# A change to a kernel

A Trainium2 kernel in Tile. Each change is traced through the code before it is run; then its result is given, and at the end why.

## The inputs

From the reference program:

~~~python
D_MODEL = 1024
BATCH = 1
SEQ = 1024
DEPTH = 1
DEC_BATCH = 8
DEC_SEQ = 1
PAST_LEN = 512
PAGE_SIZE = 128
D_MIX = D_MODEL
HEAD_DIM = 64
D_NSA = D_MIX // 2
N_HEADS = D_NSA // HEAD_DIM
N_KV = 2
GROUP = N_HEADS // N_KV
D_KV = 2 * N_KV * HEAD_DIM
CMP_BLOCK = 64
N_SELECT = 16
WINDOW = 512
Q_BLOCK = 64
D_POOL = D_MIX // 4
POOL_WINDOWS = (2, 4, 8, 16)
N_POOL_GROUPS = 4
POOL_GROUP_DIM = D_POOL // N_POOL_GROUPS
POOL_MAX = 16
D_GMLP = D_MIX - D_NSA - D_POOL
N_GMLP_GROUPS = 4
GMLP_GROUP_DIM = D_GMLP // N_GMLP_GROUPS
CHUNK = 128
D_IN = 2 * D_NSA + 3 * D_KV + 3 * N_HEADS + 2 * D_POOL + 3 * D_GMLP
EPS = 1e-6
NEG_INF = -1e30
SEL_FORCED = 1e4
SEL_INVALID = -1e4
kernel_name = 'hymba_nsa_pool_gmlp_step'
_first_inputs = setup_inputs
_narrow_inputs = setup_inputs
~~~

The reference program's inputs, by name, type and shape:

~~~text
x_prompt: float32 [1, 1024, 1024]
x_sample: float32 [8, 1, 1024]
cache_kv_cmp: float32 [1, 40, 128, 2, 2, 64]
cache_kv_sel: float32 [1, 40, 128, 2, 2, 64]
cache_kv_win: float32 [1, 8, 512, 2, 2, 64]
state_pool: float32 [1, 8, 15, 256]
page_table: int32 [8, 4]
norm_pre: float32 [1, 1024]
w_in: float32 [1, 1024, 3096]
cmp_pe: float32 [1, 2, 64, 64]
cmp_w1: float32 [1, 2, 64, 64]
cmp_w2: float32 [1, 2, 64, 64]
pool_w: float32 [1, 4, 64, 64]
pool_scale: float32 [1, 256]
gmlp_norm: float32 [1, 256]
gmlp_ws: float32 [1, 4, 128, 128]
gmlp_bs: float32 [1, 4, 128]
w_out: float32 [1, 1024, 1024]
norm_post: float32 [1, 1024]
~~~

## The kernel

This version passes the check below. Parts that the changes do not touch are left out, as marked.

~~~python
from contextlib import ExitStack
from inspect import isgeneratorfunction
import numpy as np
import concourse.bass as bass
import concourse.tile as tile
from concourse import mybir
from concourse._compat import with_exitstack
F32 = mybir.dt.float32
F16 = mybir.dt.float16
I32 = mybir.dt.int32
AF = mybir.ActivationFunctionType
ALU = mybir.AluOpType
AX = mybir.AxisListType
NT = 1032
CH = 344
# ... lines 16 to 18 left out
(G_KSK, G_KWK, G_KSV, G_KWV, G_Q, G_KCK, G_KCV, G_ZC0, G_U0, G_ZC1, G_U1,
 G_PIN0, G_ZB0, G_PIN1, G_ZB1, G_V0, G_ZA) = (0, 1, 2, 3, 4, 8, 9, 10, 11, 12, 13, 14, 15, 16, 17, 18, 19)
CP = {}
CT = {}
CE = {}
CD = {}
def _lay(table, items):
    o = 0
    for name, n in items:
        table[name] = (o, n)
        o += n
    return o
NCT = _lay(CT, [("ts", 1024), ("tw", 640)])
NCP = _lay(CP, [("tc", 128), ("mc", 128), ("sl", 8), ("bm", 8),
                ("cnt", 32), ("qsc", 4)])
# ... lines 34 to 40 stand in the diff
    nc = tc.nc
    V, S, G, Y = nc.vector, nc.scalar, nc.gpsimd, nc.sync
    PS = bass.MemoryType.PSUM
    fp = ctx.enter_context(tc.tile_pool(name="fp", bufs=2, space=PS))
    sp = ctx.enter_context(tc.tile_pool(name="sp", bufs=2, space=PS))
    op = ctx.enter_context(tc.tile_pool(name="op", bufs=2, space=PS))
    C = tc.alloc_tile_pool(name="C", bufs=1, side="left")
    W = tc.alloc_tile_pool(name="W", bufs=1, side="left")
    X = tc.alloc_tile_pool(name="X", bufs=1, side="left")
    RW = tc.alloc_tile_pool(name="RW", bufs=1, side="right")
    D = tc.alloc_tile_pool(name="D", bufs=1, side="right")
    ctx.enter_context(tc.manual_schedule())
    def mm(out, l, r, st, en):
        nc.tensor.matmul(out, lhsT=l, rhs=r, start=st, stop=en)
# ... lines 55 to 83 left out
    live = [0]
    now = [0.0]
    pool = [0.0]
    def later(us):
        pool[0] = max(pool[0], now[0]) + us
        return pool[0]
    def until(t):
        while now[0] < t:
            yield
# ... lines 93 to 119 left out
    cpt = C.tile([128, NCP], F32, name="cpt")
    ctt = C.tile([128, NCT], F32, name="ctt")
    cdt = C.tile([128, NCD], F32, name="cdt")
    bstt = C.tile([128, 256], F32, name="bstt")
    gnb = D.tile([128, 256], F32, name="gnb")
# ... lines 125 to 127 left out
    kl = [C.tile([128, NT], F16, name=f"kl{b}") for b in range(2)]
    vn = [C.tile([128, 18, 128], F16, name=f"vn{b}") for b in range(2)]
    mxg = C.tile([128, 2, 2, NT], F16, name="mxg")
    vnh = C.tile([128, 2, 8, 256], F16, tag="mxp", name="vnh")
# ... lines 132 to 144 left out
    one1 = C.tile([128, 128], F32, name="one1")
    oda = C.tile([128, 64], F32, name="oda")
    psc2 = C.tile([128, 2], F32, name="psc2")
    R = X.tile([128, NT], F32, name="R")
    xh = [X.tile([128, NT], F16, name=f"xh{k}") for k in range(8)]
    xl = [X.tile([128, NT], F16, name=f"xl{k}") for k in range(8)]
    cet = D.tile([128, NCE], F32, name="cet")
    ssq = D.tile([128, 8], F32, name="ssq")
    nhalf32 = D.tile([128, 32], F32, name="nhalf32")
    pett = D.tile([128, 128], F32, name="pett")
# ... lines 155 to 159 left out
    ptt = D.tile([1, 32], I32, name="ptt")
    knw = [D.tile([128, 2, 8], F16, name=f"knw{b}") for b in range(2)]
    igd = D.tile([128, 2], F32, name="igd")
    def ccp(name):
        o, n = CP[name]
        return cpt[:, o:o + n]
    def ccd(name):
        o, n = CD[name]
        return cdt[:, o:o + n]
    def cce(name):
        o, n = CE[name]
        return cet[:, o:o + n]
    def t32(name, shape=None, dt=F32):
        return W.tile(shape or [128, NT], dt, tag="t32", name=name, bufs=5)
    pet = pett.rearrange("p (r c) -> p r c", r=2)
    bst = bstt.rearrange("p (f i) -> p f i", f=2)
    w1b = [swl[:, :, 0:128], swl[:, :, 128:256]]
    w2k = swl[:, :, 256:512]
    w2v = swl[:, :, 512:576]
# ... lines 179 to 191 stand in the diff
    def split_w(gi):
        raw = raws.pop(gi)
        if gi == "vg":
            ws = D.tile([128, 2, 8, 152], F16, tag="vs", name="wsvg", bufs=1)
            parts = ((raw[0], 0, 128), (raw[1], 128, 152))
# ... lines 197 to 202 stand in the diff
                later(3.8)
                G.tensor_scalar(r, r, 64.0, None, ALU.mult)
                G.tensor_tensor(ws[:, 1, :, a:b], r, ws[:, 0, :, a:b], ALU.subtract)
            else:
                V.scalar_tensor_tensor(ws[:, 1, :, a:b], r, 64.0, ws[:, 0, :, a:b], ALU.mult, ALU.subtract)
        wsp[gi] = ws
    def hilo(hi, lo, src):
        S.activation(hi, src, AF.Copy)
        V.tensor_tensor(lo, src, hi, ALU.subtract)
    xraw = {}
    def load_x(k):
        xraw[k] = t32(f"xr{k}")
        Y.dma_start(xraw[k], A["xT"][k])
    def split_x(k):
        x = xraw[k]
        g = ccd("gpre")[:, k:k + 1]
        S.activation(xh[k], x, AF.Copy, scale=g)
        V.scalar_tensor_tensor(xl[k], x, g, xh[k], ALU.mult, ALU.subtract)
    def sq_x(k):
# ... lines 222 to 230 stand in the diff
        if n not in pgv:
            pgv[n] = Y.value_load(ptt[0:1, n:n + 1], min_val=0, max_val=39)
        return bass.ds(pgv[n], 1)
    draw = {}
    def load_cmp(b):
        t = D.tile([128, 2, 512], F32, tag="draw", name=f"cr{b}", bufs=2)
        for j in range(4):
            Y.dma_start(t[:, :, j * 128:(j + 1) * 128],
                        A["ccmp"][page(b, j)].rearrange("o p (r c) -> (o p) r c", r=2))
        draw["c", b] = t
    def load_kv(kv, b):
        t = D.tile([128, 2, 512], F32, tag="draw", name=f"{kv}r{b}", bufs=2)
        for j in range(4):
            Y.dma_start(t[:, 0, j * 128:(j + 1) * 128],
                        A["csel" + kv][page(b, j)].rearrange("o p c -> (o p) c"))
        Y.dma_start(t[:, 1], A["cwin" + kv][b])
        draw[kv, b] = t
    dloads = [("c", b) for b in range(8)] + [("k", b) for b in range(8)] + [("v", b) for b in range(8)]
    def nxt_load():
        if dloads:
            kind, b = dloads.pop(0)
            if kind == "c":
                load_cmp(b)
            else:
                load_kv(kind, b)
    def dhl(name):
        return D.tile([128, 2, 1024], F16, tag="dhl", name=name, bufs=2)
    def small_w():
        for o, n, dst in ((0, 832, swl), (832, 256, wpl)):
            r = D.tile([128, n], F32, tag="draw", name=f"swr{o}", bufs=2)
            Y.dma_start(r, A["sw"][:, o:o + n])
            S.activation(dst[:, 0], r, AF.Copy, scale=64.0)
            V.scalar_tensor_tensor(dst[:, 1], r, 64.0, dst[:, 0], ALU.mult, ALU.subtract)
        r2 = D.tile([128, 4, 128], F32, tag="draw", name="swr2", bufs=2)
        Y.dma_start(r2, A["sw"][:, 1088:1600].rearrange("p (g i) -> p g i", g=4))
        V.tensor_tensor(r2, r2, cce("tril").unsqueeze(1).to_broadcast([128, 4, 128]), ALU.mult)
        r2f = r2.rearrange("p g i -> p (g i)")
        S.activation(wst[:, 0], r2f, AF.Copy, scale=64.0)
        V.scalar_tensor_tensor(wst[:, 1], r2f, 64.0, wst[:, 0], ALU.mult, ALU.subtract)
# ... lines 270 to 285 stand in the diff
        c0 = c * CH
        mm(ps, ws[:, 0, k], xh[k][:, c0:c0 + CH], st, False)
        mm(ps, ws[:, 0, k], xl[k][:, c0:c0 + CH], False, False)
# ... lines 289 to 325 stand in the diff
    ssd = D.tile([8, 1], F32, name="ssd")
    rsd = D.tile([8, 1], F32, name="rsd")
    V.tensor_scalar(ssq, pq[:, 0:8], 1.0 / 1024, EPS, ALU.mult, ALU.add)
# ... lines 329 to 346 stand in the diff
    V.tensor_scalar(psc2, ccd("psc"), 1.0 / 128, None, ALU.mult)
    def evac(t, ps, c, scale):
        c0 = c * CH
        V.scalar_tensor_tensor(t[:, c0:c0 + CH], ps, scale, R[:, c0:c0 + CH], ALU.mult, ALU.mult)
    def post_k(b, t):
        G.dma_start(A[("o_ks", "o_kw")[b]][0], t)
        kh = t32(f"kh{b}", [128, NT], F16)
        S.activation(kh, t, AF.Copy)
        V.tensor_tensor(kl[b], t, kh, ALU.subtract)
        for d in range(2):
            for k in range(2):
                G.dma_start(ka[b][d * 64:d * 64 + 64, k], kh[k * 64:k * 64 + 64, 0:1024])
        V.tensor_copy(knw[b][:, 0], kh[:, 1024:NT])
        V.tensor_copy(knw[b][:, 1], kl[b][:, 1024:NT])
    def post_v(b, t):
        G.dma_start(A[("o_ks", "o_kw")[b]][1], t)
        vh = D.tile([128, 2, 1152], F16, tag="vs", name=f"vh{b}", bufs=1)
        G.memset(vh[:, :, NT:1152], 0.0)
        hilo(vh[:, 0, :NT], vh[:, 1, :NT], t)
        Y.dma_start_transpose(out=vn[b], in_=vh.rearrange("p a c -> p (a c)"))
    def post_q(g, t):
        tv = t[:, 0:1024].rearrange("p (i c) -> p i c", c=128)
        for k in range(2):
            a = k * 64
            S.activation(qa[a:a + 64, :, 2 * g + k], tv[a:a + 64], AF.Copy)
        V.tensor_copy(qd32[:, g], t[:, 1024:NT])
        for k in range(2):
            a, b = k * 64, 64 - k * 64
            V.tensor_tensor(qa[b:b + 64, :, 2 * g + k], tv[a:a + 64], qa[a:a + 64, :, 2 * g + k], ALU.subtract)
    for gg, b in ((g0, 0), (g1, 1)):
# ... lines 377 to 380 left out
    order = [G_KSV, G_KWV, G_V0, "vg", G_Q, G_Q + 1, G_Q + 2, G_Q + 3, G_KCK, G_KCV,
             G_ZA, G_ZA + 1, G_ZA + 2, G_ZA + 3,
# ... lines 383 to 385 left out
    def prefetch(gi):
        if gi in nxt:
            split_w(nxt[gi])
        if gi in nx2:
            load_w(nx2[gi])
    def tgroup(gi, scale, post, pre=None):
# ... lines 392 to 394 left out
        prefetch(gi)
        ws = wsp[gi]
        t = t32(f"t{gi}")
        for c in range(3):
            if c == 0 and pre is not None:
                evac(t, pre, c, scale)
                continue
            ps = fp.tile([128, 512], F32, tag="f", name=f"ps{gi}_{c}")[:, :CH]
            for k in range(8):
                t_mms(ps, ws, c, k, k == 0, k == 7)
            def done(c=c, ps=ps):
                evac(t, ps, c, scale)
# ... lines 407 to 409 left out
    def compress(jobs, nm, fin):
        ps = sp.tile([128, 1024], F32, tag="s", name=f"cps{nm}")
        for q, (r, hl, c0, dst) in enumerate(jobs):
            o = ps[:, q * 512:q * 512 + 512]
            mm(o, w1b[r][:, 0], hl[:, 0, c0:c0 + 512], True, False)
            mm(o, w1b[r][:, 0], hl[:, 1, c0:c0 + 512], False, False)
            mm(o, w1b[r][:, 1], hl[:, 0, c0:c0 + 512], False, True)
        def done():
            th = D.tile([128, 1024], F32, tag="th", name=f"th{nm}", bufs=1)
            S.activation(th, ps, AF.Tanh, scale=1.0 / 128)
            V.scalar_tensor_tensor(th, th, 1.0, ps, ALU.add, ALU.mult)
            for q, (r, hl, c0, dst) in enumerate(jobs):
                V.tensor_reduce(dst, th[:, q * 512:q * 512 + 512].rearrange("p (n c) -> p n c", c=64), AX.X, ALU.add)
            hold[fin] = 1
        return 1.3, done
    chl = {}
    def add_pe(b):
        x = draw["c", b]
        for r in range(2):
            xv = x[:, r].rearrange("p (n c) -> p n c", c=64)
            G.tensor_tensor(xv, xv, pet[:, r].unsqueeze(1).to_broadcast([128, 8, 64]), ALU.add)
# ... lines 431 to 437 stand in the diff
        add_pe(0)
        add_pe(1)
        prep("c", 0)
        yield 0, None
        for b in range(8):
            if b < 6:
                add_pe(b + 2)
            if b < 7:
                prep("c", b + 1)
            hl = chl.pop(("c", b))
            yield compress([(r, hl, r * 512, ms[:, r, b * 8:b * 8 + 8]) for r in range(2)], f"d{b}", f"cd{b}")
    kchl = {}
    def post_kc(r, t):
        G.dma_start(A["o_kc"][r], t)
        x = t32(f"xk{r}", [128, 1024])
        V.tensor_tensor(x.rearrange("p (n c) -> p n c", c=64), t[:, 0:1024].rearrange("p (n c) -> p n c", c=64),
                        pet[:, r].unsqueeze(1).to_broadcast([128, 16, 64]), ALU.add)
        hl = t32(f"kch{r}", [128, 2, 1024], F16)
        hilo(hl[:, 0], hl[:, 1], x)
        kchl[r] = hl
    def prompt_cmp():
        for r in range(2):
            yield compress([(r, kchl[r], h * 512, mp[:, r, h * 8:h * 8 + 8]) for h in range(2)], f"p{r}", f"cp{r}")
        need("cp0", "cp1")
        mph = D.tile([128, 2, 2, 16], F16, name="mph")
        for r in range(2):
            S.activation(mph[:, r, 0], mp[:, r], AF.Copy, scale=2.0 ** -7)
            V.scalar_tensor_tensor(mph[:, r, 1], mp[:, r], 2.0 ** -7, mph[:, r, 0], ALU.mult, ALU.subtract)
        mv = D.tile([128, 2, 4, 2, 16], F16, name="mv")
        V.memset(mv, 0.0)
        for k in range(2):
            for h in range(2):
                V.tensor_copy(mv[k * 64:k * 64 + 64, h, :, k],
                              mph[k * 64:k * 64 + 64, 1, h].unsqueeze(1).to_broadcast([64, 4, 16]))
# ... lines 472 to 484 left out
        def done():
            kf = kca.rearrange("p h k n -> p h (k n)")
            S.activation(kf[:, 0], ps[:, 0:32], AF.Copy, scale=2.0 ** -12)
            V.memset(kf[:, 1], 0.0)
            for k in range(2):
                r, c = slice(k * 64, k * 64 + 64), slice(k * 16, k * 16 + 16)
                V.scalar_tensor_tensor(kf[r, 1, c], ps[r, c], 2.0 ** -12, kf[r, 0, c], ALU.mult, ALU.subtract)
            vc = D.tile([128, 64], F32, name="vc")
            S.activation(vc, o2, AF.Copy, scale=2.0 ** -12)
            vb = t32("vb", [128, 8, 64])
            V.tensor_tensor(vb, vc.unsqueeze(1).to_broadcast([128, 8, 64]),
                            ccp("bm").unsqueeze(2).to_broadcast([128, 8, 64]), ALU.mult)
            hilo(vbd[:, 0], vbd[:, 1], vb.rearrange("p s d -> p (s d)"))
            hold["kvc"] = 1
        yield 0.35, done
    def cmp_attn(bt):
        yield from wait("kvc", "invg")
# ... lines 502 to 511 left out
        def done():
# ... lines 513 to 517 left out
            m = W.tile([128, 32], F32, tag="cm", name=f"cm{bt}", bufs=1)
            m3 = m.rearrange("p (i s) -> p i s", s=8)
            mb = m.unsqueeze(2).to_broadcast([128, 32, 16])
            V.tensor_tensor(t, ps.rearrange("p (i s n) -> p i s n", s=8, n=16),
                            tab.unsqueeze(2).to_broadcast(B4), ALU.add)
            yield
            V.tensor_reduce(m, tf, AX.X, ALU.max)
            V.tensor_tensor(tf, tf, mb, ALU.subtract)
            tq = t.rearrange("p i s n -> p i (s n)")
            V.tensor_tensor(t, t, ccp("sl").unsqueeze(1).unsqueeze(3).to_broadcast(B4), ALU.mult)
            S.activation(tq, tq, AF.Exp)
            yield
            V.tensor_tensor(t, t, mk.unsqueeze(2).to_broadcast(B4), ALU.mult)
# ... lines 531 to 535 left out
            hl = t32(f"chl{bt}", [128, 2, 512], F16)
            tt = t.rearrange("p i s n -> p (i s n)")
            S.activation(hl[:, 0], tt, AF.Copy)
            yield
            V.tensor_tensor(hl[:, 1], tt, hl[:, 0], ALU.subtract)
            Y.dma_start_transpose(out=pct[:, bt * 8:bt * 8 + 8], in_=hl.rearrange("p h c -> p (h c)"))
            hold[f"pct{bt}"] = 1
            grab(-2)
        yield 1.7, done
    def dec_q():
        V.memset(qd, 0.0)
        for k in range(2):
            a = k * 64
            src = qd32[a:a + 64].rearrange("p g b -> p b g")
            V.tensor_copy(qd[a:a + 64, 0, :, k * 4:k * 4 + 4], src)
            V.tensor_tensor(qd[a:a + 64, 1, :, k * 4:k * 4 + 4], src, qd[a:a + 64, 0, :, k * 4:k * 4 + 4],
                            ALU.subtract)
    qdf = [qd[:, h].rearrange("p b h -> p (b h)") for h in range(2)]
    def dec_gates():
# ... lines 555 to 562 stand in the diff
        for k in range(8):
            mm(ps[0:64, 0:24], xdr[:, 0, k], ws[:, 0, k, 128:152], k == 0, False)
            mm(ps[0:64, 0:24], xdr[:, 1, k], ws[:, 0, k, 128:152], False, False)
            mm(ps[0:64, 0:24], xdr[:, 0, k], ws[:, 1, k, 128:152], False, k == 7)
        def done():
            gt = D.tile([64, 8, 3], F32, name="gt")
            gs = D.tile([64, 3], F32, name="gs")
            rr = D.tile([64, 8], F32, name="rr")
            rc = D.tile([64, 1], F32, name="rc")
            V.tensor_tensor(rr, R[0:64, 1024:NT], cce("oneh")[0:64], ALU.mult)
            V.tensor_reduce(rc, rr, AX.X, ALU.add)
            V.tensor_scalar(rc, rc, -1.0 / 64, None, ALU.mult)
            V.tensor_tensor(gt, ps[0:64, 0:24].rearrange("p (s j) -> p s j", j=3),
                            cce("gsel")[0:64].rearrange("p (s j) -> p s j", j=3), ALU.mult)
            V.tensor_reduce(gs, gt.rearrange("p s j -> p j s"), AX.X, ALU.add)
            S.activation(gs, gs, AF.Exp, scale=rc)
# ... lines 579 to 584 left out
    def dec_k():
        st = sp.tile([128, 2, 8, 4, 16], F32, tag="s", name="st")
        for b in range(8):
# ... lines 588 to 591 left out
            hl = chl.pop(("k", b))
            for br in range(2):
                for j in range(4):
                    c0 = br * 512 + j * 128
                    mm(st[:, br, b, j], hl[:, 0, c0:c0 + 128], qd[:, :, b], True, False)
                    mm(st[:, br, b, j, 0:8], hl[:, 1, c0:c0 + 128], qd[:, 0, b], False, True)
            def done(b=b):
                both = D.tile([128, 2, 4, 16, 8], F32, tag="th", name="stl", bufs=1)
                lo, sts = both[:, 0], both[:, 1]
                for br in range(2):
                    lb = lo[:, :, br * 8:br * 8 + 8].rearrange("p j b h -> p b j h")
                    S.activation(lb, st[:, br, :, :, 8:16], AF.Copy)
# ... lines 604 to 607 left out
    def dec_soft():
        prep("v", 0)
        mdh = D.tile([128, 2, 2, 64], F16, name="mdh")
        for r in range(2):
            S.activation(mdh[:, r, 0], ms[:, r], AF.Copy, scale=2.0 ** -7)
            V.scalar_tensor_tensor(mdh[:, r, 1], ms[:, r], 2.0 ** -7, mdh[:, r, 0], ALU.mult, ALU.subtract)
        mdd = D.tile([128, 2, 2, 64], F16, name="mdd")
        for h in range(2):
            V.tensor_copy(mdd[:, h], mdh[:, 1, h].unsqueeze(1).to_broadcast([128, 2, 64]))
# ... lines 617 to 629 left out
        def done_a():
            S.activation(kcd[:, 0], ps[:, 0:64], AF.Copy, scale=2.0 ** -12)
            V.scalar_tensor_tensor(kcd[:, 1], ps[:, 0:64], 2.0 ** -12, kcd[:, 0], ALU.mult, ALU.subtract)
            S.activation(vcd[:, 0], ps[:, 64:192], AF.Copy, scale=2.0 ** -12)
            V.scalar_tensor_tensor(vcd[:, 1], ps[:, 64:192], 2.0 ** -12, vcd[:, 0], ALU.mult, ALU.subtract)
# ... lines 635 to 638 left out
        s2 = sp.tile([128, 1024], F32, tag="s", name="s2")
        for br in range(2):
            o = s2[br * 64:br * 64 + 64, 512:520]
# ... lines 642 to 644 left out
        for j in range(4):
            nc.tensor.transpose(s2[:, j * 128:j * 128 + 128], sts[:, j].rearrange("p b h -> p (b h)"), cce("ident"))
        def done_b():
            pd = D.tile([128, 640], F32, tag="th", name="pd", bufs=1)
            V.tensor_tensor_reduce(pd[:, 0:520], s2[:, 0:520], cce("td"), cce("nsl"), 3e38, ALU.add, ALU.min,
                                   sm[:, 0:1])
            S.activation(pd[:, 0:520], pd[:, 0:520], AF.Exp, bias=sm[:, 0:1], scale=-1.0, accum_out=sm[:, 1:2])
# ... lines 652 to 656 left out
            S.activation(ph[:, 0, 0:520], pd[:, 0:520], AF.Copy, scale=sm[:, 1:2])
            yield
            V.scalar_tensor_tensor(ph[:, 1, 0:520], pd[:, 0:520], sm[:, 1:2], ph[:, 0, 0:520],
                                   ALU.mult, ALU.subtract)
            ptd = D.tile([128, 10, 128], F16, name="ptd")
            Y.dma_start_transpose(out=ptd, in_=ph.rearrange("p h c -> p (h c)"))
# ... lines 663 to 669 left out
        def done_c():
# ... lines 671 to 673 left out
            S.activation(pc, pc, AF.Exp, bias=sm[0:64, 2:3], scale=-1.0, accum_out=sm[0:64, 3:4])
# ... lines 675 to 678 left out
            S.activation(pch[:, 0], pc, AF.Copy, scale=sm[0:64, 3:4])
            V.scalar_tensor_tensor(pch[:, 1], pc, sm[0:64, 3:4], pch[:, 0], ALU.mult, ALU.subtract)
            pcd = D.tile([128, 1, 64], F16, name="pcd")
            Y.dma_start_transpose(out=pcd, in_=pch.rearrange("p h c -> p (h c)"))
            hold["pcd"] = pcd
        yield 0.15, done_c
    def dec_v():
# ... lines 686 to 688 left out
        for b in range(8):
            if b < 7:
                prep("v", b + 1)
            hl = chl.pop(("v", b))
            if b == 0:
# ... lines 694 to 697 left out
                p2 = pcd[:, 0]
                mm(od[:, 0], vcd[:, 0], p2, False, False)
                mm(od[:, 0], vcd[0:64, 1], p2[0:64], False, False)
            for br in range(2):
                for j in range(4):
# ... lines 703 to 705 left out
                    mm(od[:, :, b * 8:b * 8 + 8], hl[:, 0, c0:c0 + 128], ptd[:, j:j + 6:5, q0:q0 + 8], False, False)
                    mm(od[:, 0, b * 8:b * 8 + 8], hl[:, 1, c0:c0 + 128], ptd[:, j, q0:q0 + 8], False, en)
            def done():
                t = D.tile([128, 64], F32, name="odt")
                S.activation(t, od[:, 1], AF.Copy)
                V.tensor_tensor(oda, od[:, 0], t, ALU.add)
            yield 0.45, (done if b == 7 else None)
    def n_mms(ps, ws, i, c0, n):
        for k in range(8):
            a, l = xh[k][:, i * 128:i * 128 + 128], xl[k][:, i * 128:i * 128 + 128]
            mm(ps, a, ws[:, 0, k, c0:c0 + n], k == 0, False)
            mm(ps, l, ws[:, 0, k, c0:c0 + n], False, False)
            mm(ps, a, ws[:, 1, k, c0:c0 + n], False, k == 7)
    def d_mms(ps, ws, c0):
        for k in range(8):
            w0, w1 = ws[:, 0, k, c0:c0 + 128], ws[:, 1, k, c0:c0 + 128]
            mm(ps, w0, xh[k][:, 1024:NT], k == 0, False)
            mm(ps, w0, xl[k][:, 1024:NT], False, False)
            mm(ps, w1, xh[k][:, 1024:NT], False, k == 7)
    yza_t = {}
    def vgroup():
        big = C.tile([128, 2, 8, 256], F32, tag="yza", name="vbig")
        yza_t["v"] = big
        v32 = big[:, 0]
        ws = wsp[G_V0]
        for h in range(2):
            ps = fp.tile([128, 4, 128], F32, tag="f", name=f"v0ps{h}")
            for t4 in range(4):
                n_mms(ps[:, t4], ws, h * 4 + t4, 0, 128)
            def done_0(h=h, ps=ps):
                S.activation(v32[:, h * 4:h * 4 + 4, 0:128], ps, AF.Copy, scale=1.0 / 64)
            yield 5.4, done_0
            prefetch((G_V0, "vg")[h])
        wg = wsp["vg"]
        ps = fp.tile([128, 512], F32, tag="f", name="vdps")
        d_mms(ps[:, 0:8], ws, 0)
        d_mms(ps[:, 8:16], wg, 0)
        def done_d(ps=ps):
            V.scalar_tensor_tensor(vnd, ps[:, 0:16].rearrange("p (f b) -> p f b", f=2), 1.0 / 64,
                                   R[:, 1024:NT].unsqueeze(1).to_broadcast([128, 2, 8]), ALU.mult, ALU.mult)
# ... lines 746 to 754 left out
        def done_s(ps=ps):
            vf = vnd.rearrange("p f b -> p (f b)")
            V.tensor_scalar(sqd, ps[:, 0:16], 1.0 / 64, EPS, ALU.mult, ALU.add)
            G.tensor_tensor(sqd, sqd, nhalf32[:, 0:16], ALU.pow)
# ... lines 759 to 763 left out
            G.dma_start(A["o_gvs"], vnd)
        yield 0.1, done_s
        for i0, n in ((0, 3), (3, 3), (6, 2)):
# ... lines 767 to 770 left out
            def done_1(i0=i0, n=n, pv=pv):
                S.activation(v32[:, i0:i0 + n, 128:256], pv[:, :, 0:128], AF.Copy, scale=1.0 / 64)
                for t in range(n):
                    S.activation(invg[:, i0 + t].rearrange("p s j -> p (s j)"), pv[:, t, 128:152], AF.Exp,
                                 scale=rsn[:, i0 + t:i0 + t + 1])
                if i0 == 6:
                    V.tensor_scalar(invg, invg, 1.0, 2.0 ** -10, ALU.add, ALU.mult)
                    hold["invg"] = 1
                    return vnorm()
            yield 1.6 * n, done_1
    def vnorm():
        big = yza_t.pop("v")
        v32, sq = big[:, 0], big[:, 1]
        S.activation(sq, v32, AF.Square)
        yield
        ss = D.tile([128, 8, 4], F32, name="vss")
        V.tensor_reduce(ss, sq.rearrange("p t (g c) -> p (t g) c", c=64), AX.X, ALU.add)
        r2 = D.tile([128, 8], F32, name="vr2")
        V.tensor_tensor(r2, rst, rst, ALU.mult)
        V.tensor_tensor(ss, ss, r2.unsqueeze(2).to_broadcast([128, 8, 4]), ALU.mult)
# ... lines 791 to 807 stand in the diff
        if c == 0:
            need("vn")
            yza_t["z"] = C.tile([128, 8, 512], F32, tag="yza", name="yza")
        yza = yza_t["z"]
        ws = wsp[G_ZA + c]
        def half(h):
            ps = fp.tile([128, 4, 128], F32, tag="f", name=f"zps{c}{h}")
            for t4 in range(4):
                n_mms(ps[:, t4], ws, h * 4 + t4, 0, 128)
                if t4 == 1:
                    yield 2.7, None
            def done():
                for t4 in range(4):
                    i = h * 4 + t4
                    S.activation(yza[:, i, c * 128:c * 128 + 128], ps[:, t4], AF.Tanh, scale=rsh[:, i:i + 1])
# ... lines 823 to 825 left out
        yield from half(1)
        ps = fp.tile([128, 512], F32, tag="f", name=f"zdps{c}")
        d_mms(ps[:, 0:8], ws, 0)
        def done_d():
            zt = C.tile([128, 2, 8], F32, tag="zt", name=f"zt{c}", bufs=2)
            V.scalar_tensor_tensor(zt[:, 0], ps[:, 0:8], 1.0 / 64, R[:, 1024:NT], ALU.mult, ALU.mult)
            S.activation(zt[:, 1], zt[:, 0], AF.Tanh, scale=0.5)
# ... lines 833 to 836 left out
        yield from half(0)
    def dec_mix():
# ... lines 839 to 845 left out
        hilo(md[:, 0], md[:, 1], t)
        yield 0, None
    def post_silu(nm):
        def f(t):
# ... lines 850 to 853 left out
            S.activation(y, t, AF.Tanh, scale=0.5)
# ... lines 855 to 857 left out
            else:
                G.tensor_scalar(y, y, 1.0, None, ALU.add)
                G.tensor_tensor(y, y, t, ALU.mult)
                yield from until(later(4.0))
# ... lines 862 to 865 left out
    def post_u(f2):
        def f(t):
            while f"zc{f2}" not in hold:
                yield
            G.tensor_tensor(t, t, hold.pop(f"zc{f2}"), ALU.mult)
            grab(-1)
            yield from until(later(2.3))
            hold[f"w{f2}"] = t
        return f
    def gmlp(f2):
        yield from wait("vn", f"w{f2}")
# ... lines 877 to 880 left out
        def fin():
            V.tensor_scalar(yc[:, 1024:NT], vnd[:, f2], ccd("ws0")[:, f2:f2 + 1], ccd("bs0")[:, f2:f2 + 1],
                            ALU.mult, ALU.add)
            G.tensor_tensor(yc, yc, hold.pop(f"w{f2}"), ALU.mult)
            grab(-1)
            yield from until(later(2.3))
            yield
            S.activation(mxg[:, f2, 0], yc, AF.Copy)
            G.tensor_tensor(mxg[:, f2, 1], yc, mxg[:, f2, 0], ALU.subtract)
            grab(-1)
            yield from until(later(3.3))
            hold[f"mxg{f2}"] = 1
        for h in range(2):
            ps = fp.tile([128, 4, 128], F32, tag="f", name=f"gp{f2}{h}")
            for n4 in range(4):
                n = h * 4 + n4
                for g2 in range(2):
                    g = f2 * 2 + g2
                    o = ps[g2 * 64:g2 * 64 + 64, n4]
                    l0, l1 = vnh[:, 0, n, g * 64:g * 64 + 64], vnh[:, 1, n, g * 64:g * 64 + 64]
# ... lines 901 to 904 left out
            def done(h=h, ps=ps):
                y4 = yc[:, h * 512:h * 512 + 512].rearrange("p (n i) -> p n i", i=128)
                V.scalar_tensor_tensor(y4, ps, 1.0 / 64, bst[:, f2].unsqueeze(1).to_broadcast([128, 4, 128]),
# ... lines 908 to 911 left out
    def post_pin(f2):
        def f(t):
# ... lines 914 to 916 left out
            if "mx" not in hold:
                hold["mx"] = C.tile([128, 2, 2, NT], F16, tag="mxp", name="mxp")
            hl = hold["mx"][:, f2]
            dsh = W.tile([128, 8, 16], F32, tag="dsh", name=f"dsh{f2}", bufs=1)
            Y.dma_start(dsh[:, :, 0:15], A["stT"][f2])
            G.dma_start(A["o_pp"][f2], t[:, 1009:1024])
            for h in range(2):
# ... lines 924 to 928 left out
                if h == 0:
                    G.memset(ab[:, :, 0:16], 0.0)
                    G.tensor_copy(a[:, 16:17], t[:, 0:1])
                    G.tensor_tensor(a[:, 17:528], t[:, 1:512], t[:, 0:511], ALU.add)
                else:
                    G.tensor_tensor(a[:, 2:528], t[:, 498:1024], t[:, 497:1023], ALU.add)
                if f2 == 0:
                    G.tensor_tensor(b[64:128, 16:528], a[64:128, 16:528], a[64:128, 14:526], ALU.add)
                else:
                    l4, l8 = (16, 16) if h == 0 else (4, 8)
                    G.tensor_tensor(b[:, l4:528], a[:, l4:528], a[:, l4 - 2:526], ALU.add)
                    G.tensor_tensor(a[:, l8:528], b[:, l8:528], b[:, l8 - 4:524], ALU.add)
                    G.tensor_tensor(b[64:128, 16:528], a[64:128, 16:528], a[64:128, 8:520], ALU.add)
                yield from until(later(4.8 if f2 else 2.4))
                df = a[:, 16:528]
                c = slice(h * 512, h * 512 + 512)
                for k in range(2):
# ... lines 946 to 949 left out
                    if h == 0:
                        n0 = 16
                        V.tensor_tensor(df[r, 0:16], src[r, 16:32], ccp("cnt")[r, f2 * 16:f2 * 16 + 16], ALU.mult)
                        V.tensor_tensor(df[r, 0:16], df[r, 0:16], t[r, 0:16], ALU.subtract)
                    V.scalar_tensor_tensor(df[r, n0:], src[r, 16 + n0:528], 1.0 / w, t[r, h * 512 + n0:h * 512 + 512],
                                           ALU.mult, ALU.subtract)
                S.activation(hl[:, 0, c], df, AF.Copy)
                if h == 1:
                    dd = W.tile([128, 2, 8], F32, tag="sd", name=f"sd{f2}", bufs=1)
                    V.tensor_copy(dsh[:, :, 15], t[:, 1024:NT])
                    G.dma_start(A["o_ps"][f2], dsh[:, :, 1:16])
                    for k in range(2):
# ... lines 962 to 964 left out
                        V.scalar_tensor_tensor(dd[r, 1], dd[r, 0], 1.0 / w, t[r, 1024:NT], ALU.mult, ALU.subtract)
                    S.activation(hl[:, 0, 1024:NT], dd[:, 1], AF.Copy)
                yield
                G.tensor_tensor(hl[:, 1, c], df, hl[:, 0, c], ALU.subtract)
                tend = later(1.2)
                grab(-1)
            V.tensor_tensor(hl[:, 1, 1024:NT], dd[:, 1], hl[:, 0, 1024:NT], ALU.subtract)
            grab(-1)
            hold["pin"] = 0
            yield from until(tend)
            hold[f"dh{f2}"] = 1
        return f
    def poolmm(f2):
        yield from wait(f"dh{f2}", f"zb{f2}")
        mxp = hold["mx"]
        hl = mxp[:, f2]
        y = hold.pop(f"zb{f2}")
        w = wpl[:, :, f2 * 128:f2 * 128 + 128]
        def fin():
            S.activation(mxp[:, f2, 0], y, AF.Copy)
            G.tensor_tensor(mxp[:, f2, 1], y, mxp[:, f2, 0], ALU.subtract)
            grab(-1)
            yield from until(later(3.3))
            hold[f"mxp{f2}"] = 1
        for c in range(3):
            ps = fp.tile([128, 512], F32, tag="f", name=f"pp{f2}{c}")[:, :CH]
            c0 = c * CH
            mm(ps, w[:, 0], hl[:, 0, c0:c0 + CH], True, False)
            mm(ps, w[:, 0], hl[:, 1, c0:c0 + CH], False, False)
            mm(ps, w[:, 1], hl[:, 0, c0:c0 + CH], False, True)
            def done(c=c, c0=c0, ps=ps):
                V.scalar_tensor_tensor(y[:, c0:c0 + CH], ps, psc2[:, f2:f2 + 1], y[:, c0:c0 + CH],
# ... lines 997 to 1000 left out
    qs = ccp("qsc")
    def weave(main, side, per):
        owed = 0.0
        while True:
            c = chunk(main)
            if c is None:
                return
            bg_step()
            owed += c
            while side and owed >= per:
                owed -= per
                if chunk(side[0]) is None:
                    side.pop(0)
                    continue
# ... lines 1015 to 1020 stand in the diff
    weave(vgroup(), side, PARAM["p0"])
    side.append(dec_gates())
    for g in range(4):
        weave(group_q(g), side, PARAM["p1"])
    flush()
    dec_q()
    side += [dec_k(), dec_soft()]
    weave(tgroup(G_KCK, 1.0 / 64, lambda t: post_kc(0, t)), side, PARAM["p2"])
    weave(tgroup(G_KCV, 1.0 / 64, lambda t: post_kc(1, t)), side, PARAM["p2"])
    side += [prompt_cmp(), dec_v()]
    Y.dma_start(ctt, A["ct"])
    for c in range(4):
        weave(zagroup(c), side, PARAM["p3"])
# ... lines 1034 to 1037 left out
    AT = tc.alloc_tile_pool(name="AT", bufs=1, side="right", reuse_waits="tile")
    outp = {}
    live[0] = 0
# ... lines 1041 to 1044 left out
    def qk(u):
        i, s0, nh = u
        nt = i + 1 + min(i + 1, 5)
        P = AT.tile([128, nh, nt * 128], F32, tag="P", name=f"P{i}_{s0}", bufs=2)
        sm = AT.tile([128, nh, 4], F32, tag="sm", name=f"sm{i}_{s0}", bufs=4)
        for h in range(nh):
# ... lines 1051 to 1055 left out
            banks = []
            for br, n, o in spans(i):
                T = n * 128
# ... lines 1059 to 1068 left out
                banks.append((ps, z))
            for (br, n, o), (ps, z) in zip(spans(i), banks):
                T = n * 128
# ... lines 1072 to 1075 left out
                S.activation(p, p, AF.Exp, bias=sm[:, h, br:br + 1], scale=-1.0, accum_out=sm[:, h, 2 + br:3 + br])
        return P, sm
    def norm_a(u, P, sm):
# ... lines 1079 to 1082 left out
        H = AT.tile([128, 2, nh, nt * 128], F16, tag="H", name=f"H{i}_{s0}", bufs=2)
        for h in range(nh):
            for br, n, o in spans(i):
                c = slice(o * 128, (o + n) * 128)
                S.activation(H[:, 0, h, c], P[:, h, c], AF.Copy, scale=sm[:, h, 2 + br:3 + br])
        return H
    def norm_b(u, P, sm, H):
        i, s0, nh = u
        nt = i + 1 + min(i + 1, 5)
        for h in range(nh):
            for br, n, o in spans(i):
                c = slice(o * 128, (o + n) * 128)
                V.scalar_tensor_tensor(H[:, 1, h, c], P[:, h, c], sm[:, h, 2 + br:3 + br], H[:, 0, h, c],
                                       ALU.mult, ALU.subtract)
        pt = AT.tile([128, 2 * nh * nt, 128], F16, tag="T", name=f"T{i}_{s0}", bufs=3)
        Y.dma_start_transpose(out=pt, in_=H.rearrange("p a h c -> p (a h c)"))
        return pt
    obank = {}
    def pv(u, pt):
# ... lines 1102 to 1106 left out
        for h in range(nh):
# ... lines 1108 to 1111 left out
            for br, n, off in spans(i):
                for j in range(n):
                    kt = i + 1 - n + j
                    q = h * nt + off + j
                    mm(o, pt[:, q], vn[br][:, kt:kt + 10:9, c], first, False)
                    first = False
                    mm(o[:, 0:64], pt[:, nh * nt + q], vn[br][:, kt, c], False, False)
# ... lines 1119 to 1126 left out
    def combine(i, h):
        ob = obank.pop((i, h)).rearrange("p (s h d) -> p s h d", h=2, d=64)
        c = slice(h * 256, h * 256 + 256)
        t = AT.tile([128, 4, 64], F32, tag="mt", name=f"mt{i}_{h}", bufs=1)
        S.activation(t, ob[:, :, 1], AF.Copy, scale=rsc[:, i:i + 1])
# ... lines 1132 to 1134 left out
        if h == 0:
            hold["mh"] = AT.tile([128, 2, 512], F16, tag="mh", name=f"mh{i}", bufs=1)
        hl = hold["mh"]
        S.activation(hl[:, 0, c], tf, AF.Copy)
        yield
        V.tensor_tensor(hl[:, 1, c], tf, hl[:, 0, c], ALU.subtract)
        if h == 1:
            Y.dma_start_transpose(out=qa[:, i], in_=hl.rearrange("p a c -> p (a c)"))
# ... lines 1143 to 1145 left out
    def open_out():
        X.release()
        outp["O"] = tc.alloc_tile_pool(name="O", bufs=1, side="left", reuse_waits="tile")
# ... lines 1149 to 1157 left out
    def load_wo(q, pool=None):
        f = forder[q]
        if pool is None:
            wor[f] = RW.tile([128, 1024], F32, tag="raw", name=f"wor{f}", bufs=1)
# ... lines 1162 to 1164 left out
        later(1.5)
        wot[f] = now[0] + 5.0
        G.dma_start(wor[f], A["wo"][f])
    def split_wo():
        todo = list(range(1, 8))
        def more():
            while todo and sum(free):
# ... lines 1172 to 1174 left out
                elif busy():
# ... lines 1176 to 1182 left out
        for q, f in enumerate(forder):
# ... lines 1184 to 1186 left out
            raw = wor.pop(f)
            w = outp["O"].tile([128, 2, 1024], F16, name=f"wo{f}")
            S.activation(w[:, 0], raw, AF.Copy, scale=64.0)
            V.scalar_tensor_tensor(w[:, 1], raw, 64.0, w[:, 0], ALU.mult, ALU.subtract)
# ... lines 1191 to 1196 left out
            if q == 1:
                Y.dma_start(outp["gpb"], A["gpb"])
# ... lines 1199 to 1203 left out
    def mixl(f, hl, i):
        if f < 4:
            return hold[f"ma{i}"][:, hl * 4 + f]
        t = hold["mx"] if f < 6 else mxg
        return t[:, (f - 4) % 2, hl, i * 128:i * 128 + 128]
    def outproj(i):
        O = outp["O"]
        xr = O.tile([128, 1024], F32, tag="xr", name=f"xr{i}", bufs=1)
        Y.dma_start(xr, A["xn"][i * 128:(i + 1) * 128])
        sq = O.tile([128, 4], F32, tag="sq", name=f"sq{i}", bufs=2)
# ... lines 1214 to 1217 left out
        def fin():
            o32 = rows[0]
            G.tensor_tensor(sq[:, 2:3], sq[:, 0:1], sq[:, 1:2], ALU.add)
            G.tensor_scalar(sq[:, 2:3], sq[:, 2:3], 1.0 / 1024, 4096 * EPS, ALU.mult, ALU.add)
# ... lines 1222 to 1226 left out
        for n in range(2):
            ps = fp.tile([128, 512], F32, tag="f", name=f"op{i}{n}")
            c = slice(n * 512, n * 512 + 512)
            for q, f in enumerate(forder):
                while f not in wo:
                    yield 0, None
                yield from wait(("mxg0", "mxg1", "mxp1", "mxp0")[q] if q < 4 else f"ma{i}")
# ... lines 1234 to 1247 left out
    def dec_out():
        yield from wait("mxp0", "mxp1", "mxg0", "mxg1")
# ... lines 1250 to 1277 left out
        yield from wait("dsq")
# ... lines 1279 to 1297 left out
    def take(budget):
        banks = 0
# ... lines 1300 to 1307 left out
        if c:
            budget -= c
            banks = 1
# ... lines 1311 to 1368 left out
def _consts():
    f = np.float32
    p = np.arange(128)[:, None]
    cp = np.zeros((128, NCP), f)
    ce = np.zeros((128, NCE), f)
# ... lines 1374 to 1425 left out
def _layout(inp):
# ... lines 1427 to 1442 left out
    wt = [ks[:, :128], kw[:, :128], ks[:, 128:], kw[:, 128:]]
# ... lines 1444 to 1454 left out
    ws = a["gmlp_ws"][0]
# ... lines 1456 to 1490 left out
def kernel(**inputs):
# ... lines 1492 to 1495 left out
    A = {}
    for k, v in arrays.items():
        A[k[3:-5]] = nc.dram_tensor(k, v.shape, mybir.dt.from_np(v.dtype), kind="ExternalInput").ap()
    for k, shape in _SPEC.items():
        A[k] = nc.dram_tensor(f"{k}_dram", shape, F32, kind="ExternalOutput").ap()
# ... lines 1501 to 1507 left out
    pr = lambda n: kv[n][:1024][None, None]
# ... lines 1509 to 1516 left out
~~~

## The check

Each version is built for the chip and then run in the instruction-level simulator with its race detector on. The run must end, and the outputs must be finite and agree with the reference within bounds. A version can fail by a data race, a semaphore race, a deadlock, NaN or inf, wrong values, a read of memory that it has not written, or a refusal by the build. The simulator fills memory that was never written with NaN and refuses most reads of bytes that still belong to an earlier tile. Tile gives a tile its slot at its first write; tiles of one tag take their slots in the order in which the code first writes them, while other ready work may be reordered; a deadlock over slots is found when the kernel is built.

## Change 1, to the kernel above

~~~diff
--- before.py
+++ after.py
@@ -34,7 +34,7 @@
 NCE = _lay(CE, [("ident", 128), ("bones", 128), ("tril", 128), ("oneh", 8), ("td", 520), ("tcd", 64),
                 ("gsel", 24), ("nsl", 1)])
 NCD = _lay(CD, [("gpre", 8), ("gpost", 8), ("psc", 2), ("gn", 2), ("ws0", 2), ("bs0", 2)])
-PARAM = {"s1": 5.6, "s2": 5.4, "banks": 2, "p0": 4.0, "p1": 4.0, "p2": 1.8, "p3": 2.5}
+PARAM = {"s1": 5.2, "s2": 5.4, "banks": 2, "gp": "v", "p0": 4.0, "p1": 4.0, "p2": 1.8, "p3": 2.5}
 NCX = 128 + 256 + 256
 @with_exitstack
 def tile_hymba(ctx: ExitStack, tc: tile.TileContext, A: dict):
@@ -179,13 +179,21 @@
     w2b = [swl[:, :, 576:704], swl[:, :, 704:832]]
     raws = {}
     wsp = {}
+    early = (G_KWK, G_KWV, "vg", G_Q + 1, G_Q + 3, G_KCV, G_ZA + 1, G_ZA + 3)
     def load_w(gi):
-        raw = D.tile([128, 8, 128], F32, tag="draw", name=f"raw{gi}", bufs=2) if gi == G_KWK else RW.tile([128, 8, 128], F32, tag="raw", name=f"raw{gi}", bufs=1)
+        if gi in early:
+            raw = D.tile([128, 8, 128], F32, tag="rawd", name=f"raw{gi}", bufs=1)
+        else:
+            raw = RW.tile([128, 8, 128], F32, tag="raw", name=f"raw{gi}", bufs=1)
         if gi == "vg":
             Y.dma_start(raw, A["wvg"][:, :, 0:128])
             rg = D.tile([128, 8, 24], F32, name="rawg")
             Y.dma_start(rg, A["wvg"][:, :, 128:152])
             raw = (raw, rg)
+        elif gi == G_KSK:
+            Y.dma_start(raw[:, 0:2], A["wt"][gi][:, 0:2])
+            load_x(0)
+            Y.dma_start(raw[:, 2:8], A["wt"][gi][:, 2:8])
         else:
             Y.dma_start(raw, A["wt"][gi])
         raws[gi] = raw
@@ -197,6 +205,14 @@
         else:
             ws = X.tile([128, 2, 8, 128], F16, tag="ws", name=f"ws{gi}", bufs=2)
             parts = ((raw, 0, 128),)
+            if gi == G_KSK:
+                for k0, k1 in ((0, 2), (2, 8)):
+                    S.activation(ws[:, 0, k0:k1], raw[:, k0:k1], AF.Copy, scale=64.0)
+                    V.scalar_tensor_tensor(ws[:, 1, k0:k1], raw[:, k0:k1], 64.0, ws[:, 0, k0:k1],
+                                           ALU.mult, ALU.subtract)
+                    if k0 == 0:
+                        split_x(0)
+                parts = ()
         for r, a, b in parts:
             S.activation(ws[:, 0, :, a:b], r, AF.Copy, scale=64.0)
             if "attn" in hold:
@@ -222,9 +238,12 @@
         x = xraw.pop(k)
         if k == 0:
             S.activation(acc, x, AF.Square)
+            return
+        if k in (2, 5):
+            G.tensor_tensor(x, x, x, ALU.mult)
         else:
             S.activation(x, x, AF.Square)
-            (V if k > 5 else G).tensor_tensor(acc, acc, x, ALU.add)
+        (G if k in (1, 3, 4) else V).tensor_tensor(acc, acc, x, ALU.add)
     pgv = {}
     def page(b, j):
         n = b * 4 + j
@@ -270,16 +289,14 @@
     S.dma_start(cdt, A["cd"])
     acc = t32("acc")
     load_w(G_KSK)
-    load_x(0)
-    load_w(G_KWK)
     load_x(1)
     load_x(2)
+    load_x(3)
+    Y.dma_start(ptt, A["pt"])
     V.memset(nhalf, -0.5)
     V.memset(nhalf32, -0.5)
     V.memset(one1, 1.0)
     split_w(G_KSK)
-    split_x(0)
-    split_w(G_KWK)
     pa = [sp.tile([128, 1024], F32, tag="s", name=f"pa{i}") for i in range(2)]
     pf = [fp.tile([128, 512], F32, tag="f", name=f"pf{i}") for i in range(2)]
     def t_mms(ps, ws, c, k, st, en):
@@ -289,37 +306,31 @@
         mm(ps, ws[:, 1, k], xh[k][:, c0:c0 + CH], False, en)
     g0 = [pa[0][:, 0:CH], pa[0][:, 512:512 + CH], pf[0][:, :CH]]
     g1 = [pa[1][:, 0:CH], pa[1][:, 512:512 + CH], pf[1][:, :CH]]
-    ws0, ws1 = wsp[G_KSK], wsp[G_KWK]
+    ws0 = wsp[G_KSK]
     for k in range(8):
         if k < 7:
             split_x(k + 1)
         sq_x(k)
-        if k + 3 < 8:
-            load_x(k + 3)
+        if k + 4 < 8:
+            load_x(k + 4)
+        if k == 2:
+            load_w(G_KWK)
+        if k == 4:
+            load_w(G_KSV)
+            Y.dma_start(cet, A["ce"])
+        if k == 5:
+            split_w(G_KWK)
+        if k == 7:
+            load_w(G_KWV)
         for c in range(3):
             t_mms(g0[c], ws0, c, k, k == 0, k == 7)
-        for c in range(3):
-            t_mms(g1[c], ws1, c, k, k == 0, k == 7)
-        if k == 3:
-            load_w(G_KSV)
-        if k == 5:
-            Y.dma_start(cet, A["ce"])
-        if k == 6:
-            split_w(G_KSV)
-            load_w(G_KWV)
-    small_w()
-    Y.dma_start(cpt, A["cp"])
-    Y.dma_start(ptt, A["pt"])
-    Y.dma_start(pett, A["cx"][:, 0:128])
-    nxt_load()
-    nxt_load()
-    Y.dma_start(gnb, A["cx"][:, 128:384])
-    Y.dma_start(bstt, A["cx"][:, 384:640])
-    ws2 = wsp[G_KSV]
-    p2 = op.tile([128, 512], F32, tag="o", name="p2")
-    pq = op.tile([128, 512], F32, tag="o", name="pq")
-    for k in range(4):
-        t_mms(p2[:, :CH], ws2, 0, k, k == 0, False)
+        for b in range(k * 4, k * 4 + 4):
+            page(b // 4, b % 4)
+    ws1 = wsp[G_KWK]
+    for k in range(8):
+        t_mms(g1[0], ws1, 0, k, k == 0, k == 7)
+    pq = pf[0][:, 352:361]
+    pr2 = pf[0][:, 368:376]
     for i in range(8):
         mm(pq[:, i:i + 1], acc[:, i * 128:i * 128 + 128], one1[:, 0:1], True, True)
     mm(pq[0:8, 8:9], acc[:, 1024:NT], one1[:, 0:1], True, True)
@@ -329,18 +340,30 @@
     G.tensor_tensor(rst, ssq, nhalf[:, 0:8], ALU.pow)
     V.tensor_scalar(ssd, pq[0:8, 8:9], 1.0 / 1024, EPS, ALU.mult, ALU.add)
     G.tensor_tensor(rsd, ssd, nhalf[0:8, 0:1], ALU.pow)
+    split_w(G_KSV)
     dg = t32("dg", [128, 8, 128])
     V.tensor_tensor(dg, cce("ident").unsqueeze(1).to_broadcast([128, 8, 128]),
                     rst.unsqueeze(2).to_broadcast([128, 8, 128]), ALU.mult)
     dgd = D.tile([8, 8], F32, name="dgd")
     V.tensor_scalar(dgd, cce("ident")[0:8, 0:8], rsd, None, ALU.mult)
-    for k in range(4, 8):
-        t_mms(p2[:, :CH], ws2, 0, k, False, k == 7)
-    for q, (a, b, l, r) in enumerate(((0, 512, one1, dg[:, 0:4]), (512, 1024, one1, dg[:, 4:8]),
-                                      (1024, NT, one1[0:8], dgd))):
-        pr = op.tile([128, 512], F32, tag="o", name=f"pr{q}")
-        mm(pr[:, 0:b - a], l, r if q == 2 else r.rearrange("p a b -> p (a b)"), True, True)
-        S.activation(R[:, a:b], pr[:, 0:b - a], AF.Copy)
+    for c in (1, 2):
+        for k in range(8):
+            t_mms(g1[c], ws1, c, k, k == 0, k == 7)
+    prs = [op.tile([128, 512], F32, tag="o", name=f"pr{q}") for q in range(2)]
+    mm(prs[0], one1, dg[:, 0:4].rearrange("p a b -> p (a b)"), True, True)
+    mm(prs[1], one1, dg[:, 4:8].rearrange("p a b -> p (a b)"), True, True)
+    mm(pr2, one1[0:8], dgd, True, True)
+    S.activation(R[:, 0:512], prs[0], AF.Copy)
+    S.activation(R[:, 512:1024], prs[1], AF.Copy)
+    V.tensor_copy(R[:, 1024:NT], pr2)
+    ws2 = wsp[G_KSV]
+    p2 = op.tile([128, 512], F32, tag="o", name="p2")
+    for k in range(8):
+        t_mms(p2[:, :CH], ws2, 0, k, k == 0, k == 7)
+    Y.dma_start(cpt, A["cp"])
+    Y.dma_start(pett, A["cx"][:, 0:128])
+    Y.dma_start(gnb, A["cx"][:, 128:384])
+    Y.dma_start(bstt, A["cx"][:, 384:640])
     V.tensor_scalar(rsn, rst, -1.0 / 64, None, ALU.mult)
     V.tensor_scalar(rsh, rst, 1.0 / 128, None, ALU.mult)
     V.tensor_scalar(rsc, rst, 2.0 ** -17, None, ALU.mult)
@@ -431,7 +454,9 @@
     def prep(kind, b):
         x = draw.pop((kind, b))
         hl = dhl(f"{kind}h{b}")
-        hilo(hl[:, 0], hl[:, 1], x.rearrange("p r c -> p (r c)"))
+        xf = x.rearrange("p r c -> p (r c)")
+        S.activation(hl[:, 0], xf, AF.Copy)
+        (G if kind in PARAM["gp"] else V).tensor_tensor(hl[:, 1], xf, hl[:, 0], ALU.subtract)
         chl[kind, b] = hl
         nxt_load()
     def dec_cmp():
@@ -555,8 +580,9 @@
         xdr = D.tile([128, 2, 8, 64], F16, tag="th", name="xdr", bufs=1)
         for h, xx in ((0, xh), (1, xl)):
             for k in range(8):
-                V.tensor_copy(xdr[:, h, k].rearrange("p (b h) -> p b h", h=8),
+                G.tensor_copy(xdr[:, h, k].rearrange("p (b h) -> p b h", h=8),
                               xx[k][:, 1024:NT].unsqueeze(2).to_broadcast([128, 8, 8]))
+        yield 0, None
         yield 0, None
         ws = wsp["vg"]
         ps = op.tile([128, 512], F32, tag="o", name="gps")
@@ -791,17 +817,16 @@
         V.tensor_scalar(ss, ss, 1.0 / 64, EPS, ALU.mult, ALU.add)
         ssf = ss.rearrange("p t g -> p (t g)")
         G.tensor_tensor(ssf, ssf, nhalf32, ALU.pow)
-        yield
-        yield
+        yield from until(later(8.0))
         V.tensor_tensor(ss, ss, rst.unsqueeze(2).to_broadcast([128, 8, 4]), ALU.mult)
         v4 = v32.rearrange("p t (g c) -> p (t g) c", c=64)
         V.tensor_tensor(v4, v4, ssf.unsqueeze(2).to_broadcast([128, 32, 64]), ALU.mult)
-        yield
-        V.tensor_tensor(v32, v32, gnb.unsqueeze(1).to_broadcast([128, 8, 256]), ALU.mult)
+        G.tensor_tensor(v32, v32, gnb.unsqueeze(1).to_broadcast([128, 8, 256]), ALU.mult)
+        yield from until(later(6.0))
         S.activation(vnh[:, 0], v32, AF.Copy)
-        yield
-        V.tensor_tensor(vnh[:, 1], v32, vnh[:, 0], ALU.subtract)
+        G.tensor_tensor(vnh[:, 1], v32, vnh[:, 0], ALU.subtract)
         G.dma_start(A["o_gv"], v32[:, 7])
+        yield from until(later(6.0))
         hold["vn"] = 1
     def zagroup(c):
         prefetch(G_ZA + c)
@@ -1015,6 +1040,9 @@
                 bg_step()
     def group_q(g):
         return tgroup(G_Q + g, qs[:, g:g + 1], lambda t: post_q(g, t))
+    small_w()
+    nxt_load()
+    nxt_load()
     side = [dec_cmp()]
     weave(tgroup(G_KSV, 1.0 / 64, lambda t: post_v(0, t), pre=p2[:, :CH]), side, PARAM["p0"])
     weave(tgroup(G_KWV, 1.0 / 64, lambda t: post_v(1, t)), side, PARAM["p0"])
~~~

### Trace

**Step 1, the hunks.**
- PARAM: `s1` 5.2 and a new key `gp` = "v".
- `load_w`: weights in `early` go to D tag `rawd` (bufs=1), the others to RW tag `raw` (bufs=1). G_KSK loads in two DMAs with `load_x(0)` between.
- `split_w`: G_KSK is split in k ranges 0:2 and 2:8, with `split_x(0)` inside.
- `sq_x`: for k=2 and k=5 the square moves from S to G and the add from G to V.
- Prologue: `load_x(3)` and `ptt` are loaded early; KWK loads at k=2 and splits at k=5.
- Main loop: only g0 accumulates; `page` is called 32 times. g1 follows the loop.
- `pq` and `pr2` become columns of `pf[0]`; `p2` comes after two `pr` tiles in tag `o`.
- `prep`: kind "v" subtracts on G.
- `dec_gates`: the `xdr` copies move to G, with one more `yield 0, None`.
- `vnorm`: two tensor operations move to G, with timed waits.
- `small_w` and two `nxt_load` move to just before the weaves.

**Step 2, names and order in load/split.** `load_w(G_KSK)` calls `load_x`, and `split_w` calls `split_x`. Both are defined after their callers but before the first call, and `xraw` exists by then. `split_x(0)` needs `cdt`, which is loaded by `S.dma_start(cdt, A["cd"])` before. The two pieces 0:2 and 2:8 cover all eight k in `raw` and both halves of `ws`; `parts = ()` skips the general loop and `wsp[gi] = ws` still runs. Complete.

**Step 3, tag `t32`, bufs=5.** Is there a slot for each x tile and `acc`? First writes are xr0, xr1, xr2, xr3, then `acc` in `sq_x(0)`: exactly five. At k=0, `load_x(4)` follows `sq_x(0)`, whose Square is the last read of xr0, so xr4 takes that slot. At k=3, `load_x(7)` takes xr3's slot after the G add. `split_x(k+1)` at k=6 asks for xr7, loaded at k=3. No trip needs a tile not yet loaded. `dg` comes later, into a slot freed by `sq_x(4)`; its 4096 bytes fit in 4128.

**Step 4, the sum of squares.** k=0: S writes acc. k=1, 3, 4: S squares, G adds. k=2, 5: G multiplies x by itself, V adds. k=6, 7: S squares, V adds. Every k is added once, and `split_x(k)` reads x before the in-place square. Tile tracks the crossings between G and V on `acc`. The sum is right.

**Step 5, tags `raw`, `rawd`, `ws`.** KSK (`raw`), KWK (`rawd`, k=2), KSV (`raw`, k=4, after KSK's split), KWV (`rawd`, k=7, after KWK's split at k=5). By `order`, the later ones alternate: V0 raw, vg rawd, Q raw, Q+1 rawd, up to KCV rawd, ZA raw. Each reuse follows the split that frees the slot, provided `nxt`/`nx2` mean one and two ahead; their lines are left out. For `ws` (bufs=2): KSK, KWK, then KSV into KSK's slot. `split_w(G_KSV)` is emitted after the g0 matmuls of k=7, its last readers, so S waits on PE work already issued. KWV takes KWK's slot after all of g1. No cycle appears.

**Step 6, `pq` in g0's bank.** Can `start=True` on `pf[0][:, 352:361]` hurt g0[2] in columns 0:344? The Trainium skill's PSUM page says `first_mm` clears the bank's bits but not its data; an open group would then be overwritten. g0[2] closes at k=7 inside the loop, before any pq matmul, and nothing accumulates there again. The nine pq groups are single matmuls on different columns, as is `pr2` at 368:376. 376 columns fit in 512, and the evacuation reads only `:CH`. V reads pq and PE later writes pr2 in the same bank; Tile serializes same-bank pairs of engines, and pr2 also depends on `dgd`, which V derives from pq. Safe.

**Step 7, tag `o`, bufs=2.** pr0, pr1, then `p2`. p2's first matmul waits for `S.activation(R[:, 0:512], prs[0], AF.Copy)`, emitted earlier and dependent only on earlier PE work. On S the KSV split precedes it, which needs a load issued at k=4. On V that split's second half precedes `dg`, and PE needs `dg` only after g1. Nothing points backward. R's columns 0:512, 512:1024 and 1024:NT are all written, the last by V from PSUM, which is legal.

**Step 8, page registers.** `page(b // 4, b % 4)` with b from 4k to 4k+3 gives n = 0..31 over the loop. `ptt` was issued on Y before it. Formerly the eight `c` loads filled the same cache `pgv` with 32 values used again by k and v, so the number kept is unchanged. `b` is rebound later and no closure depends on it.

**Step 9, moved `small_w`.** Who reads `swl`, `wpl`, `wst` sooner? The first visible reader is `compress` in `dec_cmp`, run inside the weave after `small_w()`. `tril` is in `cet`, loaded at k=4. In tag `draw`, swr0, swr832, swr2, c0, c1 take two slots in turn, each freed by an already emitted split. `add_pe(0)` and `add_pe(1)` find their entries, and `pett` is loaded before.

**Step 10, `prep` and `vnorm` on G.** All operands (`xf`, `hl`, `v32`, `gnb`, `vnh`) are SBUF, so G may take them. `"c" in "v"` and `"k" in "v"` are false. In `vnorm`, could `until` never end? It waits for `now` to reach about 20 µs later; `need("vn")` comes after four q groups, KCK and KCV, far more claimed time than that. How `need` and the background queue run is left out. The `o_gv` DMA is emitted before `hold["vn"]`, so the reuse of `yza` tracks it.

**Step 11, `dec_gates`.** The `xdr` copies are SBUF to SBUF, fp16 to fp16. The extra yield lets one more main chunk pass between writing `xdr` and its matmuls. Tag `th` has one slot, so a deferred `compress` done written after `xdr` would have S wait on PE instructions emitted later. One yield already stood there, and side generators run one after another; when dones run is in left-out lines. This stays a small open risk.

**Step 12, space.** D grows by `rawd`, 8·128·4 = 4096 bytes. Lines 125-127, 132-144 and 155-159 hold tiles, so the total cannot be formed; a refusal remains possible, but no printed line shows one.

**Step 13, weighing.** No printed line yields a fault. The riskiest new access is `pq`/`pr2` in g0[2]'s bank, closed by `t_mms(g0[c], ws0, c, k, k == 0, k == 7)` ending the group beforehand. What remains is space, then a slot deadlock around `th` or the delayed `vnorm`. The forecast is a pass.

Verdict before the run: it passes the check (chance of passing: 77 in 100).

### Result

The version passed the check.

## Why change 1 passed

A near version deadlocked:

~~~text
DeadlockException: Deadlock detected!
Tile swr0_750 (needed by I-751, InstDMACopy from kernel.py::280) is waiting for a slot of tag 'draw' of pool 'D' (bufs=2); all of that tag's slots are held by cr0_706, cr1_711.
If the tiles on a line above must be live at the same time, raise bufs= for their tag or give some of them another tag.
  line 1529, in kernel: with tile.TileContext(nc) as tc:
~~~

From that version to this one:

~~~diff
--- before.py
+++ after.py
@@ -363,6 +363,4 @@
     Y.dma_start(cpt, A["cp"])
     Y.dma_start(pett, A["cx"][:, 0:128])
-    nxt_load()
-    nxt_load()
     Y.dma_start(gnb, A["cx"][:, 128:384])
     Y.dma_start(bstt, A["cx"][:, 384:640])
@@ -1044,4 +1042,6 @@
         return tgroup(G_Q + g, qs[:, g:g + 1], lambda t: post_q(g, t))
     small_w()
+    nxt_load()
+    nxt_load()
     side = [dec_cmp()]
     weave(tgroup(G_KSV, 1.0 / 64, lambda t: post_v(0, t), pre=p2[:, :CH]), side, PARAM["p0"])
~~~

It holds because tag `draw` (bufs=2) is filled in an order whose releases come before the next request. `small_w()` stands before the two `nxt_load()` calls. Inside it, swr2 takes swr0's slot after swr0's split. Then cr0 takes swr832's slot and cr1 takes swr2's, and the splits that release both are already emitted. After that `prep("c", 0)` reads cr0 and calls `nxt_load()` for c2, so each later load follows the release of its slot.

The near version called `nxt_load()` twice earlier, after `Y.dma_start(pett, A["cx"][:, 0:128])`. cr0 and cr1 then held both slots. Their last readers are in `prep`, run by `dec_cmp`, which enters only at `side = [dec_cmp()]`, after `small_w()`. The message names exactly this: swr0 waits for a `draw` slot, "all of that tag's slots are held by cr0_706, cr1_711".

The deciding rule is that tiles of one tag are first written in code order, that a slot is freed only when its tile's readers are done, and that under `tc.manual_schedule()` each engine issues its instructions in the order written, so readers emitted later on an engine cannot run ahead of an earlier instruction there that waits for the blocked tile. The first part is stated with the check, the second shows in the message, and the third rests on `ctx.enter_context(tc.manual_schedule())` in the kernel. The build gave no program, so nothing reached a chip.

The trace in hindsight. The forecast was right. Step 9 decided it: swr0, swr832, swr2, c0, c1 over two slots, recounted as correct. Step 13 ranked the `pq`/`pr2` bank as riskiest, while the near version broke at `draw`, which step 9 had closed.

Step 11's remark that the extra yield lets "one more main chunk pass" rests on the left-out body of `chunk`; the printed `weave` only charges `per` for that turn. Step 12 assumes that left-out lines "hold tiles". Steps 5 and 10 lean on the left-out `nxt`/`nx2` and `need`. The pass settles, for the build and simulator, the doubts about space, `th` and the delayed `vnorm`; the chip was not run.

To carry over. When loads are moved around other users of the same tag, list that tag's first writes in code order. Under `tc.manual_schedule()`, for each one beyond `bufs`, check that the last reader of the slot it takes is emitted before it, not in a generator that starts later.
